# A change to a kernel

A Trainium2 kernel in raw Bass. Each change is traced through the code before it is run; then its result is given, and at the end why.

## The inputs

From the reference program:

~~~python
D_MODEL = 1024
BATCH = 1
SEQ = 256
DEPTH = 2
DEC_BATCH = 8
DEC_SEQ = 1
PAST_LEN = 2048
PAGE_SIZE = 128
S5_WIDTH = D_MODEL // 2
S5_GROUP = 16
S5_GROUPS = S5_WIDTH // S5_GROUP
S5_STATE = 64
GDN_HEAD_DIM = 128
GDN_WIDTH = D_MODEL // 2
GDN_HEADS = GDN_WIDTH // GDN_HEAD_DIM
GDN_CONV = 4
GDN_CHUNK = 64
QKV_WIDTH = 3 * GDN_WIDTH
D_FF = (7 * D_MODEL) // 2
N_EXPERTS = 8
TOP_K = 2
N_DENSE = (DEPTH + 1) // 2
N_MOE = DEPTH // 2
N_MOD = 6
NORM_EPS = 1e-6
L2_EPS = 1e-6
IN_SIZES = (S5_WIDTH, QKV_WIDTH, GDN_WIDTH, GDN_HEADS, GDN_HEADS, D_MODEL, D_MODEL)
IN_COLS = S5_WIDTH + QKV_WIDTH + GDN_WIDTH + 2 * GDN_HEADS + 2 * D_MODEL
kernel_name = 'hybrid_s5_gdn_adaln_moe_step'
~~~

The reference program's inputs, by name, type and shape:

~~~text
x_prompt: float32 [1, 256, 1024]
x_sample: float32 [8, 1, 1024]
c_prompt: float32 [1, 1024]
c_sample: float32 [8, 1024]
state_s5_re: float32 [2, 8, 32, 64]
state_s5_im: float32 [2, 8, 32, 64]
state_gdn: float32 [2, 8, 4, 128, 128]
state_conv: float32 [2, 8, 3, 1536]
g_mix: float32 [2, 1024]
g_ffn: float32 [2, 1024]
g_final: float32 [1024]
w_ada: float32 [2, 1024, 6144]
b_ada: float32 [2, 6144]
w_in: float32 [2, 1024, 4616]
s5_lambda_re: float32 [2, 32, 64]
s5_lambda_im: float32 [2, 32, 64]
s5_log_dt: float32 [2, 32]
s5_b_re: float32 [2, 32, 64, 16]
s5_b_im: float32 [2, 32, 64, 16]
s5_c_re: float32 [2, 32, 16, 64]
s5_c_im: float32 [2, 32, 16, 64]
s5_d: float32 [2, 512]
w_s5_glu: float32 [2, 512, 2048]
gdn_conv_w: float32 [2, 4, 1536]
gdn_a_log: float32 [2, 4]
gdn_dt_bias: float32 [2, 4]
gdn_norm_w: float32 [2, 128]
w_gdn_out: float32 [2, 512, 1024]
w_out: float32 [2, 1024, 1024]
w_ffn_gate_up: float32 [1, 1024, 7168]
w_ffn_down: float32 [1, 3584, 1024]
w_router: float32 [1, 1024, 8]
b_router: float32 [1, 8]
w_exp_gate_up: float32 [1, 8, 1024, 7168]
w_exp_down: float32 [1, 8, 3584, 1024]
~~~

## The kernel

This version passes the check below. Parts that the changes do not touch are left out, as marked.

~~~python
import math
from contextlib import ExitStack
import numpy as np
import concourse.bass as bass
from concourse import mybir
ALU = mybir.AluOpType
ACT = mybir.ActivationFunctionType
AX = mybir.AxisListType
F32 = mybir.dt.float32
F32R = mybir.dt.float32r
I32 = mybir.dt.int32
P = 128
D = 1024
SEQ = 256
NB = 8
N = SEQ + NB
KD = D // P
DEPTH = 2
S5W = D // 2
G5, C5, ST = 32, 16, 64
UT = S5W // P
JT = G5 * ST // P
HD = 128
NH = 4
QT = 3 * NH
TAPS = 4
HALF = SEQ // 2
NC = SEQ // HALF
# ... lines 29 to 35 stand in the diff
RING = 7
SPL = 4
ADA_T = 6 * D // P
ADA_S = KD * 2
# ... lines 40 to 51 left out
OUT_S, OUT_POOL = KD * NH // SLOT + KD, 5
UP_S, DOWN_S = 2 * FT * KD // SLOT, FT * KD // SLOT
FFN_S = UP_S + DOWN_S
MIX0_END = ADA_S * (2 + len(ADA_IN[0])) + MIX_S
# ... lines 56 to 62 stand in the diff
               ("lam_re", JT), ("lam_im", JT), ("log_dt", JT), ("a_log", NH), ("dt_bias", NH), ("g_final", KD),
               ("b_router", NE), ("quad", 4)):
    COLS[_n] = (_at, _w)
    _at += _w
NCOL = _at
MASKS = ["ident", "upper", "strict", "blk", "blkT", "lev0", "lev1", "lev2"]
BASE = 16
def trunk_program(nc, x_in, c_in, cols_in, masks_in, iota_in, sel_in, bpk_in, cpk_in, bt_in, s5s_in, gdn_in, conv_in,
                  wab_in, wr_in, w_in, y_out, s5_out, gdnp_out, gdns_out, conv_out):
    with ExitStack() as ctx:
        def sb(name, shape, dt=F32):
            return ctx.enter_context(nc.sbuf_tensor(name, shape, dt))
        sems = {}
        def sem(name):
            if name not in sems:
                sems[name] = ctx.enter_context(nc.semaphore(name))
            return sems[name]
        xT = sb("xT", [P, KD, N])
        hT = sb("hT", [P, KD, N])
        slab = sb("slab", [P, QT * (3 + N) + QT * N])
# ... lines 83 to 85 left out
        ring = sb("ring", [P, RING, SLOT * P])
# ... lines 87 to 90 left out
        cols = sb("cols", [P, DEPTH, NCOL])
        masks = sb("masks", [P, len(MASKS), P])
        selw = sb("selw", [P, NE, NE])
# ... lines 94 to 96 left out
        whi = sb("whi", [P, SPL, SLOT * P], F32R)
        wlo = sb("wlo", [P, SPL, SLOT * P], F32R)
        s5s = sb("s5s", [P, DEPTH, JT, 2, NB])
        conv0 = sb("conv0", [P, DEPTH, QT, NB, 3])
        wab = sb("wab", [P, DEPTH, KD, 2 * NH])
        wr = sb("wr", [P, KD, NE])
# ... lines 103 to 124 left out
        ywt = sb("ywt", [P, 1])
        bank = [ctx.enter_context(nc.psum_tensor(f"bank{b}", [P, 512], F32)) for b in range(8)]
        where = lambda t: nc.lookup_mls(t).memorylocations[0].addr
        arena_at, slab_at = where(arena), where(slab)
        def over(name, shape, base, at, dt=F32R):
            return nc.alloc_sbuf_tensor_at(name, shape, dt, offset=base + 4 * at)
# ... lines 131 to 133 left out
        ident, upper, strict, blk, blkT = (masks[:, i, :] for i in range(5))
        def ar(at, *shape):
            n = int(np.prod(shape))
            v = arena[:, at:at + n]
            if len(shape) == 2:
                return v.rearrange("p (a b) -> p a b", b=shape[1])
            if len(shape) == 3:
                return v.rearrange("p (a b c) -> p a b c", b=shape[1], c=shape[2])
            return v
        B1 = 1024
# ... lines 144 to 161 left out
        s0 = ar(5 * B1, NH * NB, P)
# ... lines 163 to 176 left out
        mg, lg = over("mg", [P, KD, N], slab_at, NH * (3 + N) + 4), over("lg", [P, KD, N], where(hT), 0)
        upairs = ((where(bpk), 0, where(ckk), 0), (where(cpk), 0, where(bt), 0), (arena_at, 12 * B1, arena_at, 13 * B1))
        usplit = [(over(f"uhi{i}", [P, SLOT * P], a, b), over(f"ulo{i}", [P, SLOT * P], c, e))
                  for i, (a, b, c, e) in enumerate(upairs)]
# ... lines 181 to 191 stand in the diff
        dsel = over("dsel", [P, 3, PAIR], arena_at, at_e + 4 * CH + D + N)
        dw = ar(at_e + 4 * CH + D + N + 3 * PAIR, 3, CAP)
        iota = ar(at_e + 4 * CH + D + N + 3 * PAIR + 3 * CAP, PASSES * CAP)
# ... lines 195 to 218 left out
        def taken(eng, name):
# ... lines 220 to 225 stand in the diff
        stream = Stream()
        def weights(pe):
            r = stream.pos % RING
            if stream.blk == 0:
                pe.wait_ge(landed[r], 16 * (stream.pos // RING + 1))
# ... lines 231 to 235 left out
        def mm(pe, out, rhs, start, stop):
            first = stream.blk == 0
# ... lines 238 to 249 left out
        def takes(eng, ins, name):
# ... lines 251 to 273 stand in the diff
                body(e, e, e // 2, e, e % 2, None)
            body.finish(NE)
            eng.wait_ge(sem("cnt_done"), 1)
            most = eng.value_load(cnt[0:1, 0:1])
            with eng.If(most > CAP):
                with eng.Fori(1, PASSES) as a:
                    body.begin(a * (NE + 1), a * (NP + 1), a)
                    with eng.Fori(0, NP) as i:
                        for s in range(2):
                            body(a * NE + i * 2 + s, a * (NE + 1) + i * 2 + s, a * (NP + 1) + i, i * 2 + s, s, a)
# ... lines 284 to 293 stand in the diff
            for step, n in UNITS.items():
# ... lines 295 to 312 left out
        def _(pe):
# ... lines 314 to 321 left out
                        ins.then_inc(sem("spl_used"), SPL - 1)
# ... lines 323 to 747 left out
                        ins.then_inc(sem("spl_used"), 1)
                return ins
            def dense():
                drained()
                BODY = 4 * RING
                with pe.Fori(0, UP_S // BODY) as it:
                    for s in range(BODY):
                        f, half = s // 2, s % 2
                        pe.wait_ge(sem("lo_done"), it * BODY + (s + 1))
                        if half == 0:
                            pe.wait_ge(sem("act_done"), it * (BODY // 2) + f if f >= 2 else it * (BODY // 2 - 1 + f) + 1)
# ... lines 759 to 764 left out
                        if half:
                            ins.then_inc(sem("up_full"), 1)
                for m in range(KD):
                    if m >= 2:
                        pe.wait_ge(sem("down_taken"), m - 1)
                    for k in range(FT):
                        b = m * FT + k
                        s, i = UP_S + b // SLOT, b % SLOT
                        if i == 0:
                            pe.wait_ge(sem("lo_done"), s + 1)
                        if m == 0 and k % 2 == 0:
                            pe.wait_ge(sem("al_done"), k + 2)
                        ins = split_product(bank[4 + m % 2][:, 0:N], lambda t: t[:, s % SPL, i * P:(i + 1) * P],
                                            ahi[:, k, :], alo[:, k, :], k == 0, k == FT - 1, i == 0)
                    ins.then_inc(sem("down_full"), 1)
# ... lines 780 to 786 stand in the diff
                    pe.wait_ge(sem("h_act"), 2 * KD + k + 1)
# ... lines 788 to 810 left out
                        ins = pe.matmul(o, upper[0:m, 0:m], rt[0:m, g, :], start=g == 0, stop=True)
# ... lines 812 to 829 stand in the diff
                    pe.wait_ge(sem("down_taken"), g * KD + (KD + m - 1))
                    pe.matmul(bank[4 + m % 2][:, 0:N], yh[:, m * P:(m + 1) * P], dcT[:, :], start=True, stop=False)
                    pe.matmul(bank[4 + m % 2][:, 0:N], yl[:, m * P:(m + 1) * P], dcT[:, :],
# ... lines 833 to 843 stand in the diff
                                pe.wait_ge(sem("ye_done"), g * 2 + m // 4 + 1)
# ... lines 845 to 853 left out
                                ins.then_inc(sem("down_full"), 1)
                        if t == 0:
                            ins.then_inc(sem("smp_full"), 1)
# ... lines 857 to 896 stand in the diff
                        pe.wait_ge(sem("dw_done"), g * 3 + 3)
                        pe.wait_ge(sem("down_taken"), g * KD + 2 * KD - 1)
                        for t in range(3):
# ... lines 900 to 923 stand in the diff
            mixer(1)
# ... lines 925 to 932 left out
        def _(sp):
            def segment(n0, n1, before, gone, each):
                def load(n, at=None):
                    sp.dma_start(ring[:, n % RING, :], w_in[n if at is None else at]).then_inc(landed[n % RING], 16)
# ... lines 937 to 944 left out
                for n in range(n0 + RING * (whole + 1), n1):
                    sp.wait_ge(sem(gone), each + n - n0 - RING + 1)
                    load(n)
            def mixer_slot(l, n0, n1):
                def wait(n):
                    if n == n1 - 1:
                        filled(sp, ("wo", l, KD - 1))
                    else:
                        sp.wait_ge(used, (MIX0_END - 1) * l + n - n0 + 1)
                return wait
            first = ADA_S + RING
            for n in range(first):
                if n >= RING:
                    sp.wait_ge(used, n - RING + 1)
                sp.dma_start(ring[:, n % RING, :], w_in[n]).then_inc(landed[n % RING], 16)
            sp.dma_start(cpk[:, :, :, :], cpk_in[0]).then_inc(sem("c5_in"), 16)
# ... lines 961 to 970 stand in the diff
            m1 = mixer_slot(1, FFN0_END, MIX1_END)
            for n in range(MIX1_END, MIX1_END + RING):
                m1(n - RING)
# ... lines 974 to 982 stand in the diff
            sp.wait_ge(sem("cnt_done"), 1)
            most = sp.value_load(cnt[0:1, 0:1])
            with sp.If(most > CAP):
# ... lines 986 to 988 left out
            for k in range(0, KD, 2):
                sp.wait_ge(sem("y_done"), k + 2)
                sp.dma_start(y_out[:, k:k + 2, :], hT[:, k:k + 2, :]).then_inc(sem("y_out"), 16)
            sp.wait_ge(sem("y_out"), 16 * KD // 2)
        @block.scalar
        def _(act):
            act.dma_start(cT[:, :, :], c_in).then_inc(ld["c"], 16)
            act.dma_start(cols[:, :, :], cols_in).then_inc(ld["cols"], 16)
            act.dma_start(xT[:, :, :], x_in).then_inc(ld["x"], 16)
# ... lines 998 to 1043 left out
            def mixer(l):
# ... lines 1045 to 1054 left out
                for m in range(UT + S5_STEPS):
# ... lines 1056 to 1066 left out
                    if UT <= m < UT + QT:
                        taken(act, name)
                        act.activation(cv[:, m - UT, 0:SEQ], raw[:, m - UT, 0:SEQ], ACT.Copy,
                                       scale=col(l, "conv_w", m - UT, 1)).then_inc(sem("tap_done"), 1)
                    if m == UT:
                        act.wait_ge(sem("tab_half"), l + 1)
                        act.activation(sinT[:, :, 1, 0:HALF // 2], sinT[:, :, 0, 0:HALF // 2], ACT.Copy,
                                       scale=-1.0).then_inc(sem("tab_done"), 1)
# ... lines 1075 to 1202 left out
            def high(r, land, m, count):
                act.wait_ge(landed[r], land)
                act.wait_ge(sem("spl_used"), count)
                act.activation(whi[:, m % SPL, :], ring[:, r, :], ACT.Copy).then_inc(sem("hi_done"), 1)
# ... lines 1207 to 1224 left out
            def dense_tile(it, f):
                act.wait_ge(sem("up_full"), it * (BODY // 2) + (f + 1))
                act.wait_ge(sem("act_done"), it * (BODY // 2) + (f + 1))
                act.activation(sg[:, f % 2, :], bank[2 * (f % 2)][:, 0:N], ACT.Silu).then_inc(sem("silu_done"), 1)
                act.wait_ge(sem("act_done"), it * (BODY // 2) + (f + 2))
                act.activation(ahi[:, bass.ds(it * (BODY // 2) + f, 1), :], sg[:, f % 2:f % 2 + 1, :],
                               ACT.Copy).then_inc(sem("ah_done"), 1)
# ... lines 1232 to 1243 left out
            root_next()
# ... lines 1245 to 1254 stand in the diff
            act.activation(ini[:, 1:2], ones[:, 0:1], ACT.Exp)
            shift(1, 24, 2)
            act.wait_ge(sem("pad_done"), 1)
            for g in range(3):
                m = P if g < 2 else NB
                for half in range(2):
                    name = ("ht", g, half)
                    ps = filled(act, name)
                    gives(act.activation(hth[0:m, g, 512 * half:512 * half + 512], ps[0:m, :], ACT.Copy), name)
# ... lines 1264 to 1282 stand in the diff
                    self.rows(g)
                def spilled(self):
                    act.wait_ge(sem("x_spill"), (KD + 2) * (PASSES - 1))
# ... lines 1286 to 1309 stand in the diff
            root(5)
        @block.vector
        def _(v):
# ... lines 1313 to 1489 left out
            def s5_samples(l):
# ... lines 1491 to 1497 stand in the diff
                A = [bc(c_(i).rearrange("p (u a) -> p u a", a=4)[:, :, :, None], W) for i in (12, 13, 16, 17)]
                sr, si = quads(s5s[:, l, :, 0, :]), quads(s5s[:, l, :, 1, :])
# ... lines 1500 to 1553 left out
            def conv_samples(l):
                W = [P, QT, NB]
                wv = lambda t: bc(col(l, "conv_w", QT * t, QT)[:, :, None], W)
# ... lines 1557 to 1563 stand in the diff
                    tt(e, src, wv(t), ALU.mult)
# ... lines 1565 to 1805 left out
            def mixer(l):
# ... lines 1807 to 1863 left out
                for m in range(KD):
                    name = ("go", l, m)
                    takes(v, v.tensor_tensor(hT[:, m, :], gates[:, KD + m, :], filled(v, name)[:, 0:N], ALU.mult), name)
                    v.tensor_tensor(hT[:, m, :], hT[:, m, :], gates[:, m, :], ALU.add).then_inc(sem("merged"), 1)
# ... lines 1868 to 1874 left out
                for m in range(KD):
                    residual(lambda m: (filled(v, ("wo", l, m)), lambda ins: gives(ins, ("wo", l, m))), 16, "x_mix",
# ... lines 1877 to 1884 stand in the diff
                    e = tmp[:, 0, 0:NB]
# ... lines 1886 to 1897 left out
            def route():
# ... lines 1899 to 1901 left out
                for g in range(3):
# ... lines 1903 to 1909 stand in the diff
                tt(before, other, mine, ALU.is_gt)
                tt(same, other, mine, ALU.is_equal)
                tt(same, same, bc(selw[:, None, :, :], W), ALU.mult)
# ... lines 1913 to 1916 left out
                v.tensor_tensor(rtx[:, 6:9, :], lg, bc(rtx[:, 9, 0:3, None], [P, 3, NE]),
                                ALU.subtract).then_inc(sem("sel_done"), 1)
# ... lines 1919 to 1945 left out
            class Experts:
# ... lines 1947 to 1954 left out
                def choose(self, e, a):
                    for t in range(3):
                        m = P if t < 2 else NB
                        for s in range(2):
                            p1 = pick[0:m, 0, t, bass.ds(e + s, 1)]
# ... lines 1960 to 1973 stand in the diff
                    v.tensor_tensor(acc[:, m, :], acc[:, m, :], bank[4 + m % 2][:, 0:N],
                                    ALU.add).then_inc(sem("down_taken"), 1)
                def begin(self, g, pg, a):
                    if a is not None:
# ... lines 1978 to 1988 stand in the diff
                def end(self, g, a):
# ... lines 1990 to 1992 left out
                    v.wait_ge(sem("down_taken"), g * KD + 2 * KD)
# ... lines 1994 to 2003 left out
                def onto(self, k, src):
                    return v.scalar_tensor_tensor(xT[:, k, 0:SEQ], src, mods[:, 1, 40 + k, 0:1], xT[:, k, 0:SEQ],
# ... lines 2006 to 2011 stand in the diff
                    d(self.onto(k, acc[:, k, 0:SEQ]))
                def finish(self, g):
# ... lines 2014 to 2018 left out
                    for k in range(KD):
                        v.wait_ge(sem("down_full"), g * KD + (KD + k + 1))
                        self.onto(k, bank[LAST[k]][:, 0:SEQ]).then_inc(sem("x_ffn"), 1)
                    v.wait_ge(sem("x_ffn"), 2 * KD)
                    v.tensor_copy(ini[:, 3:4], e[:, 0, 0:1]).then_inc(sem("down_taken"), KD)
                def spilled(self):
# ... lines 2025 to 2060 stand in the diff
            def low(m, count):
                v.wait_ge(sem("hi_done"), count)
                v.tensor_tensor(wlo[:, m % SPL, :], ring[:, (low.base + m) % RING, :], whi[:, m % SPL, :].bitcast(F32),
                                ALU.subtract).then_inc(sem("lo_done"), 1)
            low.base = MIX0_END
            def hidden_low(k):
                v.wait_ge(sem("hh_done"), k + 2)
                v.wait_ge(sem("h_scaled"), KD + k + 1)
                v.scalar_tensor_tensor(hl[:, k, 0:SEQ], hT[:, k, 0:SEQ], mods[:, 0, 24 + k, 0:1],
                                       hh[:, k, 0:SEQ].bitcast(F32), ALU.add, ALU.subtract).then_inc(sem("hl_done"), 1)
            def hidden(k):
                if k == 0:
                    v.wait_ge(sem("hh_done"), 1)
                    v.tensor_tensor(hl[:, :, SEQ:N], hT[:, :, SEQ:N], hh[:, :, SEQ:N].bitcast(F32),
                                    ALU.subtract).then_inc(sem("hl_done"), 1)
                else:
                    hidden_low(k - 1)
            v.tensor_copy(ini[:, 2:3], rstd[:, 0:1]).then_inc(sem("act_done"), 1)
# ... lines 2079 to 2085 left out
                v.wait_ge(sem("silu_done"), it * (BODY // 2) + (f + 1))
                v.tensor_tensor(sg[:, f % 2, :], sg[:, f % 2, :], bank[2 * (f % 2) + 1][:, 0:N],
                                ALU.mult).then_inc(sem("act_done"), 1)
# ... lines 2089 to 2099 left out
                v.wait_ge(sem("down_full"), m + 1)
                return bank[4 + m % 2], lambda ins: ins.then_inc(sem("down_taken"), 1)
            done = 0
            for s in range(UP_S + LAG, FFN_S):
# ... lines 2104 to 2116 left out
                if s == UP_S + 24:
                    s5_gain_imag(1)
                while done < KD and (FT * (done + 1) - 1) // SLOT + SPL <= s - UP_S:
# ... lines 2120 to 2126 stand in the diff
            rounds_of(v, Experts())
            v.wait_ge(sem("end_full"), 1)
            d(mean_root(bank[4], 4, D))
# ... lines 2130 to 2136 left out
        def _(pool):
            def p(ins):
                then(pool, ins, "p")
# ... lines 2140 to 2168 left out
            def layer(l):
# ... lines 2170 to 2205 left out
                for h in range(NH):
# ... lines 2207 to 2209 left out
                    part, eg = s0[:, NB * h:NB * h + NB, :], rowb[:, 0, NB * h:NB * h + NB, None]
# ... lines 2211 to 2215 left out
                pool.dma_start(gdns_out[l], s0).then_inc(sem("gs_out"), 16)
                pool.wait_ge(sem("gs_out"), 16 * (l + 1))
            def out_low(l, i):
                pool.wait_ge(sem("ohi_done"), OUT_S * l + i + 1)
                hi, lo = gsplit[i % len(gsplit)]
                pool.tensor_tensor(lo[:, :], ring[:, out_at(l, i) % RING, :], hi[:, :].bitcast(F32),
                                   ALU.subtract).then_inc(sem("olo_pool"), 1)
# ... lines 2223 to 2226 left out
            p(pool.memset(pick[:, :, :, :], -1.0))
# ... lines 2228 to 2233 stand in the diff
                pool.wait_ge(sem(n), 32)
def _blocks(w):
    K, M = w.shape
    return w.reshape(K // P, P, M // P, P).transpose(2, 0, 1, 3)
def _slots(blocks):
    n = blocks.shape[0]
    return blocks.reshape(n // SLOT, SLOT, P, P).transpose(0, 2, 1, 3).reshape(n // SLOT, P, SLOT * P)
def _flat(tiles):
    return tiles.reshape(-1, P, P)
def _pairs(w):
    b = _blocks(w)
    h = b.shape[0] // 2
    return _flat(np.stack([b[:h], b[h:]], axis=1))
# ... lines 2247 to 2249 left out
def _const():
# ... lines 2251 to 2258 left out
    masks = np.stack([m[n] for n in MASKS], axis=1).astype(np.float32)
    iota = np.broadcast_to(np.arange(PASSES * CAP, dtype=np.float32), (P, PASSES * CAP)).copy()
    sel = np.broadcast_to((np.arange(NE)[None, :] < np.arange(NE)[:, None]).astype(np.float32), (P, NE, NE)).copy()
    return masks, iota, sel
def layouts(i):
    L = range(DEPTH)
    x = np.concatenate([i["x_prompt"][0], i["x_sample"][:, 0]], axis=0)
    c = np.concatenate([i["c_prompt"], i["c_sample"]], axis=0)
    masks, iota, sel = _const()
    feat = lambda v: v.reshape(-1, P).T
    row = lambda v: np.broadcast_to(v[None, :], (P, v.shape[0]))
    cols = []
    for l in L:
        dt = np.repeat(i["s5_log_dt"][l], ST)
        parts = dict(g_mix=feat(i["g_mix"][l]), g_ffn=feat(i["g_ffn"][l]), b_ada=feat(i["b_ada"][l]),
# ... lines 2274 to 2278 left out
        cols.append(np.concatenate([parts[n] for n in COLS], axis=1))
    cols = np.stack(cols, axis=1)
# ... lines 2281 to 2283 left out
    for part, (bn, cn) in enumerate((("s5_b_re", "s5_c_re"), ("s5_b_im", "s5_c_im"))):
# ... lines 2285 to 2296 left out
    wab = np.stack([i["w_in"][l][:, ab:ab + 2 * NH].reshape(KD, P, 2 * NH).transpose(1, 0, 2) for l in L], axis=1)
    wr = i["w_router"][0].reshape(KD, P, NE).transpose(1, 0, 2)
# ... lines 2299 to 2301 left out
    parts = [ada(0, 0)]
    for l in L:
# ... lines 2304 to 2313 left out
        for step, n in UNITS.items():
            m = LATE.get(step, 0)
            parts += [fills[k:k + n], late[at:at + m]]
            k, at = k + n, at + m
        parts += [_slots(_flat(_blocks(i["w_gdn_out"][l]))), _slots(_flat(_blocks(i["w_out"][l])))]
# ... lines 2319 to 2326 stand in the diff
                conv=conv, wab=wab, wr=wr, w=w)
# ... lines 2328 to 2350 left out
~~~

## The check

Each version is built for the chip and then run in the instruction-level simulator with its race detector on. The run must end, and the outputs must be finite and agree with the reference within bounds. A version can fail by a data race, a semaphore race, a deadlock, NaN or inf, wrong values, a read of memory that it has not written, or a refusal by the build. The simulator fills memory that was never written with NaN and refuses most reads of bytes that still belong to an earlier tile. The race detector takes semaphore waits and drains, with what follows from them, as order. Queue order serves between TensorE's matmuls and transposes, except in the row-tile case below; on another engine it does not order a compute instruction's write after an earlier compute instruction's read, whatever the distance. It also counts as data races, when nothing orders them, two engines on one PSUM bank and 32-partition quadrant, reads included; two matmuls from different row tiles of one tiling mode into one bank and quadrant; and two Pool instructions in which different Q7 cores both read or both write the same 16 partitions, the cores being counted from each operand's start partition. A wait on an engine's compute instruction covers its earlier compute instructions. Most reads of SBUF or PSUM bytes last written under another tensor's name are refused, padding included.

## Change 1, to the kernel above

~~~diff
--- before.py
+++ after.py
@@ -29,7 +29,7 @@
 FF = 7 * D // 2
 FT = FF // P
 NE = 8
-CAP = 128
+CAP = 96
 PASSES = -(-N // CAP)
 EPS = 1e-6
 SLOT = 8
@@ -56,7 +56,11 @@
 FFN0_END = MIX0_END + FFN_S
 MIX1_END = FFN0_END + ADA_S * (1 + len(ADA_IN[1])) + MIX_S
 CH = 512
-NCH = FF // CH
+BAT = 4
+NCH = FT // BAT
+ERING = 12
+CT = P // 32
+YP = 2
 COLS = {}
 _at = 0
 for _n, _w in (("g_mix", KD), ("g_ffn", KD), ("b_ada", ADA_T), ("s5_d", UT), ("conv_w", TAPS * QT), ("gdn_w", 1),
@@ -181,11 +185,12 @@
         hth, htl = over("hth", [P, 3, D], slab_at, 0), over("htl", [P, 3, D], where(bpk), 0)
         acc = cv[:, 0:KD, :]
         PAIR = 2 * CAP
-        gh, gl = over("gh", [P, KD, PAIR], where(hT), 0), over("gl", [P, KD, PAIR], arena_at, 0)
-        eh, el = over("eh", [P, FT, CAP], arena_at, 2 * B1), over("el", [P, FT, CAP], arena_at, 2 * B1 + FT * CAP)
-        at_e = 2 * B1 + 2 * FT * CAP
-        erow = ar(at_e, 2, CH)
-        srow = ar(at_e + 2 * CH, 2, CH)
+        gx = over("gx", [P, KD, PAIR], where(hT), 0, F32)
+        ea = ar(2 * B1, FT, CAP)
+        at_e = 2 * B1 + FT * CAP
+        srow = ar(at_e, 2, BAT, CAP)
+        ys = ar(at_e + 2 * BAT * CAP, KD, CAP)
+        ring2 = over("ring2", [P, ERING - RING, SLOT * P], where(whi), 0, F32)
         yh = over("yh", [P, D], arena_at, at_e + 4 * CH)
         yl = over("yl", [P, D], slab_at, QT * (3 + N) + KD * N + 4)
         dcT = over("dcT", [P, N], arena_at, at_e + 4 * CH + D)
@@ -220,6 +225,7 @@
             b, _, n = group[name]
             eng.wait_ge(free[b], n)
         landed = [sem(f"landed{r}") for r in range(RING)]
+        landed2 = [sem(f"landed2_{r}") for r in range(ERING - RING)]
         used = sem("slots_used")
         class Stream:
             pos, blk, owed = 0, 0, False
@@ -251,23 +257,25 @@
             gives(ins, name)
             b, _, n = group[name]
             eng.wait_ge(free[b], n)
-        LOADS = ("x", "c", "cols", "masks", "iota", "sel", "s5s", "conv0", "wab", "wr")
+        LOADS = ("x", "c", "cols", "masks", "iota", "route", "states", "wab")
         for b in range(8):
             sem(f"full{b}")
         ld = {n: sem(f"in_{n}") for n in LOADS}
         block = ctx.enter_context(nc.Block())
         WARM = {("ffn", 0): 11, ("mix", 1): 7, ("ffn", 1): 12}
-        TURN = 6
         LAG = SPL - 1
-        ROWS = 2
-        COMBINE = range(3, 11)
-        DCT = 11
+        BACK = 1
+        ROWS = 3
+        COMBINE = range(4, 12)
+        DCT = 12
         LAST = (0, 1, 2, 3, 5, 6, 7, 0)
         EARLY = range(24, 24 + 4 * KD, 4)
         GATHER = range(UP_S + 6, UP_S + 14, 2)
         NP = NE // 2
         def both(b):
-            return b[:, :].rearrange("p (a b) -> p a b", b=PAIR)
+            return b[:, 0:2 * PAIR].rearrange("p (a b) -> p a b", b=PAIR)
+        def four(b):
+            return b[:, 0:BAT * CAP].rearrange("p (a b) -> p a b", b=CAP)
         def rounds_of(eng, body):
             body.begin(0, 0, None)
             for e in range(NE):
@@ -284,10 +292,20 @@
                     body.end(a * (NE + 1) + NE, a)
                 body.spilled()
         ADAS = [(0, 0)] + ADA_IN[0] + [ADA_LATE[0]] + ADA_IN[1] + [ADA_LATE[1]]
-        def silu_after(m):
-            return [c for c in range(NCH) if m == KD * (c + 1) + SPL - 1]
-        def turned_after(m):
-            return [c for c in range(NCH) if m == KD * (c + 1) + TURN + SPL]
+        def batch_after(m):
+            return [c for c in range(NCH) if m == 2 * BAT * (c + 1)]
+        def half_down_after(m):
+            return [p for p in range(KD // YP) if m == UP_S + FT * YP // SLOT * (p + 1)]
+        def place(m):
+            p = m % ERING
+            return ring[:, (MIX1_END + p) % RING, :] if p < RING else ring2[:, p - RING, :]
+        def place_sem(m):
+            p = m % ERING
+            return landed[(MIX1_END + p) % RING] if p < RING else landed2[p - RING]
+        def place_count(q, m):
+            p = m % ERING
+            before = len([n for n in range(MIX1_END) if n % RING == (MIX1_END + p) % RING]) if p < RING else 0
+            return q * (16 * FFN_S // ERING) + 16 * (before + m // ERING + 1)
         Y_AFTER = [7, 11, 15]
         def unit_at(l, u):
             at, k = (FFN0_END if l else ADA_S) + UT + S5_STEPS + ADA_S * len(ADA_IN[l]), 0
@@ -780,7 +798,7 @@
                 pe.wait_ge(sem("down_taken"), KD)
                 stream.pos += FFN_S
             def experts_setup():
-                pe.wait_ge(ld["wr"], 16)
+                pe.wait_ge(ld["route"], 32)
                 pe.wait_ge(sem("h_smp"), 4)
                 ps = [open_bank(pe, ("rl", g)) for g in range(3)]
                 for k in range(KD):
@@ -812,18 +830,22 @@
                 close(ins, ("rank",))
                 drained()
             class Experts:
-                def gather(self, i, pg, sets=2):
+                def gather(self, i, pg):
                     if i == 0:
                         pe.wait_ge(sem("dsel_done"), pg * 1 + 1)
-                    if i >= sets:
-                        pe.wait_ge(sem("gh_done"), pg * 4 + (i - sets + 1))
-                        pe.wait_ge(sem("gl_done"), pg * 4 + (i - sets + 1))
                     for m in (2 * i, 2 * i + 1):
-                        for part, src in enumerate((hth, htl)):
-                            for t in range(3):
-                                ins = pe.matmul(bank[2 * (i % sets) + part][:, PAIR * (m % 2):PAIR * (m % 2) + PAIR],
-                                                src[:, t, m * P:(m + 1) * P], dsel[:, t, :], start=t == 0, stop=t == 2)
+                        for t in range(3):
+                            for src in (hth, htl):
+                                ins = pe.matmul(bank[i][:, PAIR * (m % 2):PAIR * (m % 2) + PAIR],
+                                                src[:, t, m * P:(m + 1) * P], dsel[:, t, :], start=t == 0 and src is hth,
+                                                stop=t == 2 and src is htl)
                     ins.then_inc(sem("gather_full"), 1)
+                def turn(self, q, p):
+                    pe.wait_ge(sem("e_ys"), q * (KD // YP) + p + 1)
+                    for m in range(YP * p, YP * p + YP):
+                        ins = pe.transpose(bank[4 + m // 4][0:CAP, P * (m % 4):P * (m % 4) + P], ys[:, m, :], ident)
+                    if YP * (p + 1) % 4 == 0:
+                        ins.then_inc(sem("ye_full"), 1)
                 def combine(self, m, g):
                     if m == 0:
                         pe.wait_ge(sem("ye_done"), g * 2 + 2)
@@ -833,11 +855,12 @@
                               start=False, stop=True).then_inc(sem("down_full"), 1)
                 def begin(self, g, pg, a):
                     for i in range(4):
-                        self.gather(i, pg, 3 if a is None else 2)
+                        self.gather(i, pg)
                 def end(self, g, a):
                     for m in range(KD):
                         self.combine(m, g)
                 def finish(self, g):
+                    self.turn(NE - 1, KD // YP - 1)
                     for t, (n0, n1) in enumerate(((SEQ, N), (0, SEQ))):
                         for m in range(KD):
                             if t == 0 and m % 4 == 0:
@@ -857,40 +880,31 @@
                 def spilled(self):
                     pass
                 def __call__(self, q, g, pg, e, sub, a):
-                    expert(self, q, g, pg, sub)
-            def expert(self, q, g, pg, sub):
-                base = FFN_S
+                    expert(self, q, g, pg, sub, a)
+            def expert(self, q, g, pg, sub, a):
+                def emptied(c):
+                    if a is not None or q or c >= 2:
+                        pe.wait_ge(sem("act_done"), q * NCH + (FT + 1 + max(c - 1, 0)))
+                def product(out, w, b, x, first, last):
+                    for j in range(CT):
+                        ins = pe.matmul(out[32 * j:32 * j + 32, :], w[:, b * P + 32 * j:b * P + 32 * j + 32], x,
+                                        start=first, stop=last)
+                    return ins
                 if sub == 0:
-                    pe.wait_ge(sem("gh_done"), pg * 4 + 4)
-                    pe.wait_ge(sem("gl_done"), pg * 4 + 4)
+                    pe.wait_ge(sem("gx_done"), pg * 4 + 4)
                 mine = slice(CAP * sub, CAP * sub + CAP)
-                def turn(c):
-                    pe.wait_ge(sem("act_done"), q * NCH + (FT + 1 + c + 1))
-                    if c == 0:
-                        pe.wait_ge(sem("dcT_done"), q * 1 + 1)
-                    if c >= 2:
-                        pe.wait_ge(sem("turned_done"), q * NCH + (c - 1))
-                    for t in range(CH // P):
-                        ins = pe.transpose(bank[4 + c % 2][:, CAP * t:CAP * t + CAP], erow[0:CAP, c % 2, t * P:(t + 1) * P],
-                                           ident[0:CAP, 0:CAP])
-                    ins.then_inc(sem("turned_full"), 1)
                 for s in range(UP_S):
-                    c, k = s // KD, s % KD
-                    pe.wait_ge(sem("lo_done"), q * FFN_S + (base + s + 1))
-                    if k == 0 and c >= 2:
-                        pe.wait_ge(sem("act_done"), q * NCH + (FT + 1 + c - 1))
-                    w = [t[:, s % SPL, :] for t in (whi, wlo)]
-                    o = [bank[2 * (c % 2) + half][0:CAP, :] for half in range(2)]
-                    for n, (x, part) in enumerate(((gh, 0), (gh, 1), (gl, 0))):
-                        for half in range(2):
-                            ins = pe.matmul(o[half], x[:, k, mine], w[part][:, CH * half:CH * half + CH],
-                                            start=k == 0 and n == 0, stop=k == KD - 1 and n == 2)
-                            if n == 0 and half == 0:
-                                ins.then_inc(sem("spl_used"), 1)
-                    if k == KD - 1:
-                        ins.then_inc(sem("up_full"), 1)
-                    if k == TURN and c:
-                        turn(c - 1)
+                    f, half = s // 2, s % 2
+                    c = f // BAT
+                    pe.wait_ge(place_sem(s), place_count(q, s))
+                    if s % (2 * BAT) == 0:
+                        emptied(c)
+                    o = bank[2 * (c % 2) + half][:, CAP * (f % BAT):CAP * (f % BAT) + CAP]
+                    for k in range(KD):
+                        ins = product(o, place(s), k, gx[:, k, mine], k == 0, k == KD - 1)
+                    ins.then_inc(sem("e_used"), 1)
+                    if a is None and s == BACK and not (q == 0):
+                        self.turn(q - 1, KD // YP - 1)
                     if s in COMBINE:
                         self.combine(s - COMBINE[0], g)
                     if s == DCT:
@@ -900,24 +914,28 @@
                             m = P if t < 2 else NB
                             ins = pe.transpose(bank[4][0:CAP, P * t:P * t + m], dw[0:m, t, :], ident[0:m, 0:m])
                         ins.then_inc(sem("dcT_full"), 1)
-                for s in range(DOWN_S):
-                    m = UP_S + s
-                    pe.wait_ge(sem("lo_done"), q * FFN_S + (base + m + 1))
-                    if s % (CH // P) == 0:
-                        pe.wait_ge(sem("turned_done"), q * NCH + (s // (CH // P) + 1))
-                    w = [t[:, m % SPL, :] for t in (whi, wlo)]
-                    for n, (x, part) in enumerate(((eh, 0), (eh, 1), (el, 0))):
-                        for half in range(2):
-                            ins = pe.matmul(bank[6 + half][0:CAP, :], x[:, s, :], w[part][:, CH * half:CH * half + CH],
-                                            start=s == 0 and n == 0, stop=s == FT - 1 and n == 2)
-                            if n == 0 and half == 0:
-                                ins.then_inc(sem("spl_used"), 1)
-                            if s == FT - 1 and n == 2:
-                                ins.then_inc(sem("ye_full"), 1)
-                    if s == TURN:
-                        turn(NCH - 1)
-                    if sub and UP_S + s in GATHER:
-                        self.gather(GATHER.index(UP_S + s), pg + 1)
+                for m in range(KD):
+                    if m % YP == 0 and (a is not None or q or m > YP):
+                        pe.wait_ge(sem("e_ys"), q * (KD // YP) + (m // YP - 1))
+                    for k in range(FT):
+                        b = m * FT + k
+                        s, i = UP_S + b // SLOT, b % SLOT
+                        if i == 0:
+                            pe.wait_ge(place_sem(s), place_count(q, s))
+                        if m == 0 and k % BAT == 0:
+                            pe.wait_ge(sem("act_done"), q * NCH + (FT + 1 + k // BAT + 1))
+                        ins = product(bank[6 + m // YP % 2][:, CAP * (m % YP):CAP * (m % YP) + CAP], place(s), i, ea[:, k, :],
+                                      k == 0, k == FT - 1)
+                        if i == SLOT - 1:
+                            ins.then_inc(sem("e_used"), 1)
+                            for p in half_down_after(s - BACK):
+                                if p == 0:
+                                    pe.wait_ge(sem("dcT_done"), q * 1 + 1)
+                                self.turn(q, p)
+                            if sub and s in GATHER:
+                                self.gather(GATHER.index(s), pg + 1)
+                if a is not None:
+                    self.turn(q, KD // YP - 1)
             mixer(0)
             rms(("ffn", 0))
             dense()
@@ -961,10 +979,10 @@
             sp.dma_start(bt[:, :, :, :], bt_in[0]).then_inc(sem("bt_in"), 16)
             sp.dma_start(bpk[:, :, :, :], bpk_in[0]).then_inc(sem("b_in"), 16)
             sp.dma_start(wab[:, :, :, :], wab_in).then_inc(ld["wab"], 16)
-            sp.dma_start(s5s[:, :, :, :, :], s5s_in).then_inc(ld["s5s"], 16)
-            sp.dma_start(conv0[:, :, :, :, :], conv_in).then_inc(ld["conv0"], 16)
-            sp.dma_start(selw[:, :, :], sel_in).then_inc(ld["sel"], 16)
-            sp.dma_start(wr[:, :, :], wr_in).then_inc(ld["wr"], 16)
+            sp.dma_start(s5s[:, :, :, :, :], s5s_in).then_inc(ld["states"], 16)
+            sp.dma_start(conv0[:, :, :, :, :], conv_in).then_inc(ld["states"], 16)
+            sp.dma_start(selw[:, :, :], sel_in).then_inc(ld["route"], 16)
+            sp.dma_start(wr[:, :, :], wr_in).then_inc(ld["route"], 16)
             segment(first, MIX0_END, lambda n: sp.wait_ge(used, n + 1), "slots_used", first)
             segment(MIX0_END, FFN0_END, mixer_slot(0, 0, MIX0_END), "lo_done", 0)
             segment(FFN0_END, MIX1_END, lambda n: sp.wait_ge(sem("lo_done"), n - MIX0_END + 1), "slots_used", MIX0_END - 1)
@@ -974,9 +992,9 @@
                 sp.dma_start(ring[:, n % RING, :], w_in[n]).then_inc(landed[n % RING], 16)
             def expert_weights(q, e, s0, s1):
                 for s in range(s0, s1):
-                    sp.wait_ge(sem("lo_done"), q * FFN_S + (FFN_S + s - RING + 1))
-                    r = (MIX1_END + s) % RING
-                    sp.dma_start(ring[:, r, :], w_in[e * FFN_S + (MIX1_END + s)]).then_inc(landed[r], 16)
+                    if not (s0 and s < ERING):
+                        sp.wait_ge(sem("e_used"), q * FFN_S + (s - ERING + 1))
+                    sp.dma_start(place(s), w_in[e * FFN_S + (MIX1_END + s)]).then_inc(place_sem(s), 16)
             expert_weights(0, 0, RING, FFN_S)
             for e in range(1, NE):
                 expert_weights(e, e, 0, FFN_S)
@@ -1245,10 +1263,6 @@
             for k in range(KD):
                 act.wait_ge(sem("x_mix"), KD + k + 1)
                 act.activation(xsq[:, k, :], xT[:, k, :], ACT.Square).then_inc(sem("sq_done"), 1)
-                if k >= KD - LAG:
-                    s = k - (KD - LAG)
-                    n = MIX1_END + s
-                    high(n % RING, 16 * (n // RING + 1), s, FFN_S + s + 1)
             act.wait_ge(sem("gs_out"), 32)
             act.dma_start(iota, iota_in).then_inc(ld["iota"], 16)
             root(4)
@@ -1264,19 +1278,18 @@
             act.wait_ge(sem("sel_done"), 1)
             act.activation(rtx[:, 6:9, :], rtx[:, 6:9, :], ACT.Exp).then_inc(sem("rexp_done"), 1)
             class Experts:
-                def gathered(self, i, pg, sets=2):
+                def gathered(self, i, pg):
                     act.wait_ge(sem("gather_full"), pg * 4 + (i + 1))
-                    act.activation(gh[:, 2 * i:2 * i + 2, :], both(bank[2 * (i % sets)]),
-                                   ACT.Copy).then_inc(sem("gh_done"), 1)
+                    act.activation(gx[:, 2 * i:2 * i + 2, :], both(bank[i]), ACT.Copy).then_inc(sem("gx_done"), 1)
                 def rows(self, g):
                     act.wait_ge(sem("ywt_done"), g + 1)
                     for half in range(2):
                         act.wait_ge(sem("ye_full"), g * 2 + (half + 1))
-                        act.activation(yh[:, 512 * half:512 * half + 512], bank[6 + half][:, :], ACT.Copy,
-                                       scale=ywt[:, 0:1]).then_inc(sem("yh_done"), 1)
+                        act.activation(yh[0:CAP, 512 * half:512 * half + 512], bank[4 + half][0:CAP, :], ACT.Copy,
+                                       scale=ywt[0:CAP, 0:1]).then_inc(sem("yh_done"), 1)
                 def begin(self, g, pg, a):
                     for i in range(4):
-                        self.gathered(i, pg, 3 if a is None else 2)
+                        self.gathered(i, pg)
                 def end(self, g, a):
                     self.rows(g)
                 def finish(self, g):
@@ -1286,24 +1299,20 @@
                 def __call__(self, q, g, pg, e, sub, a):
                     expert(self, q, g, pg, e, sub, a)
             def expert(self, q, g, pg, e, sub, a):
-                for m in range(FFN_S):
-                    n = MIX1_END + m
-                    if not (a is None and e == 0 and m < LAG):
-                        high(n % RING, q * (16 * FFN_S // RING) + 16 * (n // RING + 1), m, q * FFN_S + (FFN_S + m + 1))
-                    for c in silu_after(m):
-                        act.wait_ge(sem("up_full"), q * NCH + (FT + c + 1))
-                        act.wait_ge(sem("act_done"), q * NCH + (FT + 1 + c - 1))
-                        act.activation(srow[0:CAP, c % 2, :], bank[2 * (c % 2)][0:CAP, :],
-                                       ACT.Silu).then_inc(sem("silu_done"), 1)
-                    for c in turned_after(m):
-                        act.wait_ge(sem("turned_full"), q * NCH + (c + 1))
-                        act.activation(eh[:, 4 * c:4 * c + 4, :],
-                                       bank[4 + c % 2][:, 0:4 * CAP].rearrange("p (a b) -> p a b", b=CAP),
-                                       ACT.Copy).then_inc(sem("eh_done"), 1)
+                for m in range(FFN_S + 1):
+                    for c in batch_after(m):
+                        act.wait_ge(sem("e_used"), q * FFN_S + m)
+                        if not (a is None and q == 0 and c < 2):
+                            act.wait_ge(sem("act_done"), q * NCH + (FT + 1 + c - 1))
+                        act.activation(srow[:, c % 2, :, :], four(bank[2 * (c % 2)]), ACT.Silu).then_inc(sem("silu_done"), 1)
+                    for p in half_down_after(m):
+                        act.wait_ge(sem("e_used"), q * FFN_S + m)
+                        act.activation(ys[:, YP * p:YP * p + YP, :],
+                                       bank[6 + p % 2][:, 0:YP * CAP].rearrange("p (a b) -> p a b", b=CAP), ACT.Copy).then_inc(sem("e_ys"), 1)
                     if m == ROWS:
                         self.rows(g)
-                    if sub and m - LAG in GATHER:
-                        self.gathered(GATHER.index(m - LAG), pg + 1)
+                    if sub and m - 1 in GATHER:
+                        self.gathered(GATHER.index(m - 1), pg + 1)
             rounds_of(act, Experts())
             root_next()
             squares("x_ffn", KD)
@@ -1491,7 +1500,7 @@
                 name = ("bus", l)
                 ps = filled(v, name)[:, 0:2 * JT * NB].rearrange("p (u c a b) -> p u c a b", c=2, a=4, b=NB)
                 if l == 0:
-                    v.wait_ge(ld["s5s"], 16)
+                    v.wait_ge(ld["states"], 32)
                 W = [P, UT, 4, NB]
                 quads = lambda t: t.rearrange("p (u a) b -> p u a b", a=4)
                 a, b, e = (sx[:, i, :].rearrange("p (u a b) -> p u a b", a=4, b=NB) for i in range(3))
@@ -1557,7 +1566,7 @@
                 o = cv[:, :, SEQ:N]
                 e = sx[:, 0, 0:QT * NB].rearrange("p (i b) -> p i b", b=NB)
                 if l == 0:
-                    v.wait_ge(ld["conv0"], 16)
+                    v.wait_ge(ld["states"], 32)
                 tt(o, conv0[:, l, :, :, 0], wv(0), ALU.mult)
                 for t in range(1, TAPS):
                     src = conv0[:, l, :, :, t] if t < 3 else raw[:, :, 3 + SEQ:3 + N]
@@ -1877,8 +1886,6 @@
                              mods[:, l], [m])
                     if 1 <= m <= 3:
                         out_low(8 + m)
-                    if l and m >= KD - LAG:
-                        low(m - (KD - LAG), FFN_S + m - (KD - LAG) + 1)
             def residual(src, at, done, mod, tiles=range(KD)):
                 for m in tiles:
                     ps, mark = src(m)
@@ -1903,7 +1910,7 @@
                     m = P if g < 2 else NB
                     name = ("rl", g)
                     takes(v, v.tensor_tensor(lg[0:m, g], filled(v, name)[0:m, 0:NE], br[0:m], ALU.add), name)
-                v.wait_ge(ld["sel"], 16)
+                v.wait_ge(ld["route"], 32)
                 W = [P, 3, NE, NE]
                 before, same = ar(at_e, 3, NE, NE), ar(at_e + CH, 3, NE, NE)
                 mine, other = bc(lg[:, :, :, None], W), bc(lg[:, :, None, :], W)
@@ -1960,14 +1967,11 @@
                             ins = v.tensor_scalar(dsel[0:m, t, CAP * s:CAP * s + CAP], self.columns(m, a), p1, None,
                                                   ALU.is_equal)
                     ins.then_inc(sem("dsel_done"), 1)
-                def gathered(self, i, pg, sets=2):
-                    v.wait_ge(sem("gather_full"), pg * 4 + (i + 1))
-                    v.tensor_copy(gl[:, 2 * i:2 * i + 2, :], both(bank[2 * (i % sets) + 1])).then_inc(sem("gl_done"), 1)
                 def rows(self, g):
                     for half in range(2):
                         i = slice(512 * half, 512 * half + 512)
                         v.wait_ge(sem("yh_done"), g * 2 + (half + 1))
-                        v.scalar_tensor_tensor(yl[:, i], bank[6 + half][:, :], ywt[:, 0:1], yh[:, i].bitcast(F32),
+                        v.scalar_tensor_tensor(yl[0:CAP, i], bank[4 + half][0:CAP, :], ywt[0:CAP, 0:1], yh[0:CAP, i].bitcast(F32),
                                                ALU.mult, ALU.subtract).then_inc(sem("ye_done"), 1)
                 def add(self, m, g):
                     v.wait_ge(sem("down_full"), g * KD + (KD + m + 1))
@@ -1978,11 +1982,9 @@
                         v.memset(acc, 0.0).then_inc(sem("acc_zero"), 1)
                         v.wait_ge(sem("acc_zero"), a)
                     self.choose(0, a)
-                    for i in range(4):
-                        self.gathered(i, pg, 3 if a is None else 2)
                     v.memset(ywt[:, :], 0.0).then_inc(sem("ywt_done"), 1)
                     for half in range(2):
-                        v.memset(bank[6 + half][0:CAP, :], 0.0).then_inc(sem("ye_full"), 1)
+                        v.memset(bank[4 + half][0:CAP, :], 0.0).then_inc(sem("ye_full"), 1)
                     if a is None:
                         route_weights()
                     self.weigh(0, a)
@@ -2006,6 +2008,7 @@
                                                   ALU.mult, ALU.add)
                 def early(self, k):
                     if k == 0:
+                        v.wait_ge(sem("down_taken"), (NE + 1) * KD)
                         xs, e, gate = self.samples()
                         d(v.tensor_tensor(e, acc[:, :, SEQ:N], gate, ALU.mult))
                         d(v.tensor_tensor(xs, xs, e, ALU.add))
@@ -2025,36 +2028,26 @@
                     pass
                 def __call__(self, q, g, pg, e, sub, a):
                     expert(self, q, g, pg, e, sub, a)
-            four = lambda b: b[:, 0:4 * CAP].rearrange("p (a b) -> p a b", b=CAP)
             def expert(self, q, g, pg, e, sub, a):
                 for m in range(FFN_S):
-                    if not (a is None and e == 0 and m < LAG):
-                        low(m, q * FFN_S + (FFN_S + m + 1))
-                    for c in silu_after(m):
+                    for c in batch_after(m):
                         v.wait_ge(sem("silu_done"), q * NCH + (FT + c + 1))
-                        v.tensor_tensor(erow[0:CAP, c % 2, :], srow[0:CAP, c % 2, :], bank[2 * (c % 2) + 1][0:CAP, :],
+                        v.tensor_tensor(ea[:, BAT * c:BAT * c + BAT, :], srow[:, c % 2, :, :], four(bank[2 * (c % 2) + 1]),
                                         ALU.mult).then_inc(sem("act_done"), 1)
-                    for c in turned_after(m):
-                        v.wait_ge(sem("eh_done"), q * NCH + (c + 1))
-                        i = slice(4 * c, 4 * c + 4)
-                        v.tensor_tensor(el[:, i, :], four(bank[4 + c % 2]), eh[:, i, :].bitcast(F32),
-                                        ALU.subtract).then_inc(sem("turned_done"), 1)
                     if m == ROWS + 1:
                         self.rows(g)
-                    if m == DCT + LAG:
+                    if m == DCT + 1:
                         v.wait_ge(sem("dcT_full"), q * 1 + 1)
-                        v.tensor_reduce(ywt[:, 0:1], bank[4][:, 0:N], AX.X, ALU.max).then_inc(sem("ywt_done"), 1)
-                        v.tensor_scalar(dcT[:, :], bank[4][:, 0:N], 0.0, None, ALU.is_gt).then_inc(sem("dcT_done"), 1)
-                    if m - LAG in COMBINE:
-                        self.add(m - LAG - COMBINE[0], g)
+                        v.tensor_reduce(ywt[0:CAP, 0:1], bank[4][0:CAP, 0:N], AX.X, ALU.max).then_inc(sem("ywt_done"), 1)
+                        v.tensor_scalar(dcT[0:CAP, :], bank[4][0:CAP, 0:N], 0.0, None, ALU.is_gt).then_inc(sem("dcT_done"), 1)
+                    if m - 1 in COMBINE:
+                        self.add(m - 1 - COMBINE[0], g)
                     if a is None and e == NE - 1 and m in EARLY:
                         self.early(EARLY.index(m))
                     if m == UP_S:
                         self.weigh(e + 1, a)
                         if sub:
                             self.choose(e + 1, a)
-                    if sub and m - LAG in GATHER:
-                        self.gathered(GATHER.index(m - LAG), pg + 1)
             v.memset(ones[:, :], 1.0).then_inc(sem("ones_done"), 1)
             v.wait_ge(ld["masks"], 16)
             mixer(0)
@@ -2120,7 +2113,6 @@
                     residual(down, 40, "x_ffn", mods[:, 0], [done])
                     done += 1
             residual(down, 40, "x_ffn", mods[:, 0], range(done, KD))
-            low.base = MIX1_END
             mixer(1)
             norm(1, "ffn", "g_ffn", 24)
             route()
@@ -2228,6 +2220,8 @@
             p(pool.memset(hth[:, 2, :].bitcast(F32), 0.0))
             p(pool.memset(htl[:, 2, :].bitcast(F32), 0.0))
             p(pool.memset(dcT[:, :].bitcast(F32), 0.0))
+            p(pool.memset(yh[:, :].bitcast(F32), 0.0))
+            p(pool.memset(yl[:, :].bitcast(F32), 0.0))
             p(pool.memset(dsel[:, 2, :].bitcast(F32), 0.0))
             pool.memset(acc, 0.0).then_inc(sem("pad_done"), 1)
             for n in ("cv_out", "s5_out", "sp_out"):
@@ -2319,8 +2313,7 @@
         if l == 0:
             parts += [_slots(_pairs(i["w_ffn_gate_up"][0])), _slots(_flat(_blocks(i["w_ffn_down"][0])))]
     for e in range(NE):
-        parts += [i["w_exp_gate_up"][0, e].reshape(KD, P, 2, NCH, CH).transpose(3, 0, 1, 2, 4).reshape(UP_S, P, 2 * CH),
-                  i["w_exp_down"][0, e].reshape(DOWN_S, P, D)]
+        parts += [_slots(_pairs(i["w_exp_gate_up"][0, e])), _slots(_flat(_blocks(i["w_exp_down"][0, e])))]
     w = np.concatenate(parts, axis=0)
     c = np.concatenate([_fm(c), np.zeros((P, KD, 32 - c.shape[0]), np.float32)], axis=2)
     return dict(x=_fm(x), c=c, cols=cols, masks=masks, iota=iota, sel=sel, bpk=bpk, cpk=cpk, bt=bt, s5s=s5, gdn=gdn,
~~~

### Trace

1. The hunks, in order.
- Constants: CAP 128→96 (PASSES 3), BAT=4, NCH=28/4=7, ERING=12, CT=4, YP=2.
- Views: gx (F32) on hT; ea, srow, ys in the arena; ring2 on whi; at_e falls from 9216 to 2048+2688=4736.
- Semaphores landed2; loads merged into "route" and "states".
- Helpers both, four, batch_after, half_down_after, place, place_sem, place_count.
- PE: gather into banks 0-3, new turn, column-tiled product, up in banks 0-3, down in 6/7, transposes in 4/5.
- SP: expert loads paced by e_used. ACT: early `high` calls and the split removed, silu per batch, ys. Vector: ea, rows on 96 partitions, an added wait in early. Pool: memsets of yh and yl. Host: weights as slots.

2. Weight layout. UP_S=2*28*8/8=56, DOWN_S=28, FFN_S=84. `_slots(_pairs(...))` gives order (f, half, k), so slot s=2f+half holds the eight k blocks, as `f, half = s // 2, s % 2` and `b * P + 32 * j` read it. Down blocks are (m,k), and `b = m * FT + k` agrees; 224/8=28 slots. The gate is half 0 and Silu takes bank 2*(c%2). Values agree.

3. Ring arithmetic. 84/12=7 loads per place per expert, and `q * (16 * FFN_S // ERING)`=112q=16*7q. For p<7 the landed count adds the earlier n of the same residue. First trip: slots 0-6 come from the MIX1_END loop. Slots 7-11 load into ring2 with no wait of their own. Slot 12 waits e_used>=1; q=1, s=0 waits 84-11=73, which is slot 72, the last holder of place 0. e_used gets 56+28=84 per expert. This agrees at every trip.

4. Can slots 7-11 land on whi or wlo while they are in use? Just before, SP ran `m1(n - RING)` with n=MIX1_END+6, that is `filled(sp, ("wo", l, KD - 1))` for layer 1. PE reads the dense splits long before that product, and PE waited on lo_done for Vector's and ACT's part. The removed `high`/`low` calls were the later writers under the names `whi` and `wlo`. Covered. ring2 needs 20 KiB over whi (16 KiB) and wlo, which is allocated directly after; the allocator's adjacency is not printed, but the two `sb` calls are consecutive.

5. The column tiles. `out[32 * j:32 * j + 32, :]` with 32 stationary columns and 128 rows: the Trainium skill's TensorE page says the output's start partition is the column tile, and 0/32/64/96 are legal. All four share one row tile, so no row-tile conflict arises. Both operands are F32. Does a start flag harm a neighbour in the bank? Groups f in one bank run one after another and a finished group needs no bits; the PSUM page says first_mm clears bits, not data. The same holds for gather's two halves, now each summing hth and htl with one start. Columns: 4*96=384 and 2*192=384, both below 512.

6. Up banks. dense leaves act_done at 1+28=29. emptied(c): c=2 waits 7q+30, so batch 0 is done; c=6 waits 7q+34, so batch 4 is done. NCH is odd, so expert q ends on banks 0/1 and q+1 begins there: c=0 waits 7q+29, all earlier batches. For q=0, c<2 the wait is skipped, but gx_done>=4 covers ACT's reads of banks 0-3.

7. srow has the same parity: ACT at c=0 waits only act_done 7q+28, one short of batch 6 of q-1, which read srow[0]. Is that a race? ACT also waits e_used 84q+8, and PE raised it after `emptied(0)` saw 7q+29. Ordered through PE. ea is rewritten only after silu_done of the next expert, which follows PE's finished down reads.

8. Down. Batches needed at m=0: k=24 waits act_done 7q+36, all seven. Bank 6 at m=4 waits e_ys 4q+1; at m=0, 4q-1 (p=2 of q-1); m=2 waits 4q. ACT's half_down_after fires at 63, 70, 77, 84, and its loop runs to 84. PE turns at s=64, 71, 78; p=3 goes to s==BACK of the next expert, or to `finish`, or to the end when a is set. ye_full rises by two per expert.

9. Banks 4/5 carry the memset, transposes, combine and dcT. rows at m=3 reads them; combine at s=4 waits ye_done. Adds run at Vector m=5..12, dcT at 13. turn p=0 waits dcT_done q+1, which covers all earlier Vector reads, bank 5 too. ys is rewritten only after e_used that follows PE's turn.

10. Gather at s=62,64,66,68 into banks 0-3: every batch is done by slot 59. The removed `gather_full` wait of Vector's `gathered`: does Vector still order `choose` (dsel) after the earlier gather? At m=56 it has waited silu_done of batch 6, behind PE's later products. For e=7, do finish's writes to banks 0-3 follow ACT's last gathered read at m=69? `self.turn(NE - 1, KD // YP - 1)` waits e_ys 32, raised at ACT's m=84; a wait on that instruction covers the earlier copy. Closed.

11. Deadlock. ACT m=3 needs PE s=1; PE s=4 needs Vector m=4, which needs ACT m=3; PE s=64 needs ACT m=63's ys copy, which precedes gathered(0). No cycle.

12. Unwritten rows. combine reads yh, yl and dcT on 128 partitions while rows writes 96. Pool zeroes all of yh and yl under their own names before pad_done; ACT waits pad_done before any rows, and Vector and PE follow through yh_done and ye_done. dcT rows 96-127 stay zero.

13. The moved arena. yh is 6784..7808, dcT to 8072, dsel to 8648, dw to 8936, iota to 9224; s0 spans 5120..9216 and its DMA may still read. Pool waits gs_out itself inside layer. ACT waits gs_out 32 before the iota DMA. Vector's `same` at 5248 in route: PE's router waits h_act, given by ACT after its gs_out wait, so it is ordered. Eight words of iota at 9216 and other tenants of these regions lie in omitted lines, as do Pool's waits before the yl memset.

14. Merged loads: both waits ask for 32 of two DMAs, the full sum. early now waits down_taken 72=8+64, the last add of g=7. Operands with 96 partitions start at 0, which is legal.

15. Weighing. No printed line yields a fault. The riskiest new access is the unguarded ring2 load over whi and wlo, closed by SP's `filled(sp, ("wo", l, KD - 1))`. Residual risk lies in hidden arena tenants under the earlier memsets and the moved iota, where a data race would show. The forecast is a pass.

Verdict before the run: it passes the check (chance of passing: 70 in 100).

### Result

The version passed the check. It also gave the right result on a Trainium2 chip.

## Why change 1 passed

A near version failed with a data race:

~~~text
RaceCondition: Single-core race (core 0)
READ(slab) without proper synchronization with prior op WRITE(slab) which is DVE instruction #1411, but this READ is only synchronized with DVE instructions through #1410.
Prior Instruction I-42256 : DVE TensorTensor wait:S[down_full]>=72 out=[dt.float32@slab_set+5052:[[6372, 128], [1, 264]]] in=[dt.float32@slab_set+5052:[[6372, 128], [1, 264]], dt.float32@bank5_set:[[512, 128], [1, 264]]] op=AluOpType.add  update:S[down_taken]++1
[cut]
~~~

From that version to this one:

~~~diff
--- before.py
+++ after.py
@@ -2009,4 +2009,5 @@
                 def early(self, k):
                     if k == 0:
+                        v.wait_ge(sem("down_taken"), (NE + 1) * KD)
                         xs, e, gate = self.samples()
                         d(v.tensor_tensor(e, acc[:, :, SEQ:N], gate, ALU.mult))
~~~

The easiest break was `early(0)`, which reads `acc[:, :, SEQ:N]` that Vector's own `add` wrote. The near version lacked `v.wait_ge(sem("down_taken"), (NE + 1) * KD)`. Its message names the write: `down_full>=72` is g=7, m=7 (56+8+8) from bank5. It does not name the reader; `early` is the likely one, since only its line differs.

The printed waits cover every add but this one. Before the dcT transposes PE waits `down_taken` at `g * KD + 2 * KD - 1`=71, the m=6 add, hence "through #1410". At Vector m=24 batch 2's `silu_done` leads back to `act_done` 7q+30, batch 0 at m=8, and through PE's `e_used` to the same `down_taken` 71, both before the last add at m=12.

The passing kernel had the loop of `low`, PE's `lo_done` wait, `spl_used`, `high` and `hi_done`; a later `low` ordered the add, and the change removes it. The new wait needs 8+64=72, the last add itself.

The rule is the message's: a same-engine read needs a synchronised write. The Trainium skill's VectorE page says the pipeline drain does not make a read-after-write safe, but that one intervening Vector op removed the staleness; several stand here. Harm on a chip in the near version is not run.

The trace in hindsight. The forecast was right. Step 14 met the deciding line, "early now waits down_taken 72=8+64", and its count holds, but it never asked what ordered the last add without that wait. Step 15 put the greatest risk at the `ring2` load instead. Step 13 left other arena tenants and Pool's waits before the `yl` memset to omitted lines, and step 4 assumed that `wlo` follows `whi`; the pass shows no fault from these in the simulator, and the chip run gave right values.

To carry over. When a change removes a per-slot handshake between engines, find each same-engine read of an earlier write that the handshake ordered, and check that a remaining wait reaches the last write, not the one before it.
